# A change to a kernel

A Trainium2 kernel in raw Bass. Each change is traced through the code before it is run; then its result is given, and at the end why.

## The inputs

From the reference program:

~~~python
D_MODEL = 1024
BATCH = 1
SEQ = 256
DEPTH = 1
DEC_BATCH = 1
DEC_SEQ = 64
PAST_LEN = 256
CHUNK = 64
Q_BLOCK = 128
A_HEADS = 8
A_DH = 64
A_DV = 2 * A_DH
B_HEADS = 16
B_DH = 64
ROPE_THETA = 500000.0
ROPE_DIMS = A_DH // 4
N_GROUPS = 4
EXP_PER_GROUP = 8
N_EXPERTS = N_GROUPS * EXP_PER_GROUP
TOP_K = 2
D_EXPERT = 256
EPS = 1e-6
NEG_INF = -1e30
A_QW = 2 * A_HEADS * A_DH
A_KW = 2 * A_HEADS * A_DH
A_VW = A_HEADS * A_DV
B_W = B_HEADS * B_DH
IN_COLS = A_QW + A_KW + A_VW + 3 * B_W + 2 * D_MODEL
kernel_name = 'hybrid_diffattn_stickbreak_hmoe_stream_step'
_drawn_inputs = setup_inputs
def setup_inputs(seed: int = 0) -> dict:
    key = jax.random.key(seed)
    ks = jax.random.split(key, 32)
    f32 = jnp.float32
    def nrm(k, shape, scale):
        return jax.random.normal(k, shape, dtype=f32) * scale
    D = D_MODEL
    return {
        'x_prompt': nrm(ks[0], (BATCH, SEQ, D), 1.0),
        'x_sample': nrm(ks[1], (DEC_BATCH, DEC_SEQ, D), 1.0),
        'cache_a_k': nrm(ks[2], (DEPTH, DEC_BATCH, PAST_LEN, 2 * A_HEADS, A_DH), 1.0),
        'cache_a_v': nrm(ks[3], (DEPTH, DEC_BATCH, PAST_LEN, A_HEADS, A_DV), 1.0),
        'cache_b_k': nrm(ks[4], (DEPTH, DEC_BATCH, PAST_LEN, B_HEADS, B_DH), 1.0),
        'cache_b_v': nrm(ks[5], (DEPTH, DEC_BATCH, PAST_LEN, B_HEADS, B_DH), 1.0),
        'c_prompt': nrm(ks[6], (BATCH, D), 1.0),
        'c_sample': nrm(ks[7], (DEC_BATCH, D), 1.0),
        'norm1_g': 1.0 + nrm(ks[8], (DEPTH, D), 0.02),
        'norm2_g': 1.0 + nrm(ks[9], (DEPTH, D), 0.02),
        'w_ada': nrm(ks[10], (DEPTH, D, 6 * D), 0.5 * D ** -0.5),
        'b_ada': nrm(ks[11], (DEPTH, 6 * D), 0.02),
        'w_in': nrm(ks[12], (DEPTH, D, IN_COLS), D ** -0.5),
        'a_qnorm_g': 1.0 + nrm(ks[13], (DEPTH, A_DH), 0.02),
        'a_knorm_g': 1.0 + nrm(ks[14], (DEPTH, A_DH), 0.02),
        'a_lam_q1': nrm(ks[15], (DEPTH, A_DH), 0.1),
        'a_lam_k1': nrm(ks[16], (DEPTH, A_DH), 0.1),
        'a_lam_q2': nrm(ks[17], (DEPTH, A_DH), 0.1),
        'a_lam_k2': nrm(ks[18], (DEPTH, A_DH), 0.1),
        'a_subln_g': 1.0 + nrm(ks[19], (DEPTH, A_DV), 0.02),
        'w_oa': nrm(ks[20], (DEPTH, A_VW, D), A_VW ** -0.5),
        'w_ob': nrm(ks[21], (DEPTH, B_W, D), B_W ** -0.5),
        'w_out': nrm(ks[22], (DEPTH, D, D), D ** -0.5),
        'w_rg': nrm(ks[23], (DEPTH, D, N_GROUPS), D ** -0.5),
        'b_rg': nrm(ks[24], (DEPTH, N_GROUPS), 0.01),
        'w_re': nrm(ks[25], (DEPTH, D, N_EXPERTS), D ** -0.5),
        'b_re': nrm(ks[26], (DEPTH, N_EXPERTS), 0.01),
        'w1': nrm(ks[27], (DEPTH, N_EXPERTS, D, D_EXPERT), D ** -0.5),
        'w3': nrm(ks[28], (DEPTH, N_EXPERTS, D, D_EXPERT), D ** -0.5),
        'w2': nrm(ks[29], (DEPTH, N_EXPERTS, D_EXPERT, D), D_EXPERT ** -0.5),
    }
def setup_inputs(seed=0):
    import zlib
    import numpy as np
    out = dict(_drawn_inputs(seed))
    spreads = {}
    factors = {'cache_b_k': 7.11,
     'cache_b_v': 3.284,
     'norm1_g': 3.039,
     'norm2_g': 6.121,
     'a_qnorm_g': 8.0,
     'a_knorm_g': 2.926,
     'a_lam_q1': 7.977,
     'a_lam_k1': 8.0,
     'a_lam_q2': 8.0,
     'a_lam_k2': 8.0,
     'a_subln_g': 8.0,
     'b_rg': 8.0,
     'b_re': 8.0,
     'cache_a_k': 8.0,
     'cache_a_v': 8.0}
    for name, (base, spread) in spreads.items():
        noise = np.random.default_rng([zlib.crc32(name.encode()), seed]).standard_normal(out[name].shape)
        drawn = base * np.exp(spread * noise) if base else spread * noise
        out[name] = __import__('jax').numpy.asarray(drawn.astype(out[name].dtype))
    for name, factor in factors.items():
        out[name] = (out[name] * factor).astype(out[name].dtype)
    return out
~~~

## The kernel

This version passes the check below. Parts that the changes do not touch are left out, as marked.

~~~python
from contextlib import ExitStack
import numpy as np
import concourse.bass as bass
from concourse import mybir
P = 128
D = 1024
KD = D // P
SEQ, DEC, PAST = 256, 64, 256
TOK = SEQ + DEC
TILES = 3
PADDED = TILES * P
A_HEADS, B_PAIRS = 8, 8
# ... lines 13 to 20 left out
ADA_COLS = 256
UNIT = 3 * P
# ... lines 23 to 54 left out
def build(nc, t_in, t_out):
    g = t_in
    ctx = ExitStack()
    with ctx:
        def sem(name):
            return ctx.enter_context(nc.semaphore(name))
        top = nc.sbuf_base
        end = top + nc.sbuf_bytes_remaining
        def place(name, shape, dt, at):
            assert at + 4 * int(np.prod(shape[1:])) <= end, name
            return nc.alloc_sbuf_tensor_at(name, shape, dt, offset=at)
        cursor = [(top + 31) // 32 * 32]
        def take(name, shape, dt=F32):
            at = cursor[0]
            cursor[0] += (4 * int(np.prod(shape[1:])) + 31) // 32 * 32
            return place(name, shape, dt, at)
# ... lines 71 to 73 left out
        before = cst[:, C_LT:C_LT + P]
# ... lines 75 to 87 left out
        mod = take("mod", [P, 48, 2])
        gain1 = take("gain1", [P, KD, 2])
        gain2 = take("gain2", [P, KD, 2])
# ... lines 91 to 97 left out
        xnT = take("xnT", [P, KD, PADDED])
        hT_hi = take("hT_hi", [P, KD, PADDED], F32R)
        hT_lo = take("hT_lo", [P, KD, PADDED], F32R)
        oT_hi = take("oT_hi", [P, KD, TOK], F32R)
        oT_lo = take("oT_lo", [P, KD, TOK], F32R)
        hT_at = cursor[0] - 4 * (2 * KD * PADDED + 2 * KD * TOK)
        raw_at = cursor[0]
        raw = [take(f"raw{j}", [P, KD, UNIT]) for j in range(2)]
# ... lines 106 to 128 left out
        o_ss = take("o_ss", [P, 3])
        o_ln = take("o_ln", [P, 3])
# ... lines 131 to 136 stand in the diff
        b_kT = [take(f"b_kT{j}", [P, 640]) for j in range(2)]
        b_v = [take(f"b_v{j}", [P, TILES, P]) for j in range(2)]
# ... lines 139 to 144 left out
        b_end = cursor[0]
        sig = [place(f"sig{m}", [P, TOK], F32, attn_at + 4 * TOK * m) for m in range(2)]
        sig_r = [place(f"sig_r{m}", [P, TOK], F32, attn_at + 4 * TOK * (2 + m)) for m in range(2)]
        late = attn_at + 16 * TOK
        g1b = place("g1b", [P, 2, D], F32, late)
        wtmp = place("wtmp", [P, TILES, MIX_COLS], F32, late + 8192)
        cursor[0] = raw_at
# ... lines 152 to 154 left out
        cursor[0] = max(cursor[0], late + 8192 + 4 * TILES * MIX_COLS)
        moe_at = cursor[0]
        g2b = take("g2b", [P, 2, D])
        cursor[0] = hT_at
# ... lines 159 to 165 left out
        cursor[0] = moe_at + 8192
# ... lines 167 to 203 left out
        assert cursor[0] <= end, (cursor[0], end)
        ps = ctx.enter_context(nc.psum_tensor("ps", [P, 8, 512], F32))
        h2_dram = nc.dram_tensor("h2_rows", [PADDED, D], F32).ap()
        tab_dram = nc.dram_tensor("slot_table", [MAX_ROUNDS * SLOTS * EXPERTS, 3], F32).ap()
        y_dram = nc.dram_tensor("expert_rows", [1 + 2 * TOK, D], F32).ap()
        small_in = sem("small_in"); rows_in = sem("rows_in"); x_in = sem("x_in"); router_in = sem("router_in")
# ... lines 210 to 216 stand in the diff
        h_full = sem("h_full"); h_hi = sem("h_hi"); h_ready = sem("h_ready")
        split_hi = sem("split_hi"); split_done = sem("split_done"); unit_used = sem("unit_used")
# ... lines 219 to 236 left out
        b_c = sem("b_c"); b_w = sem("b_w"); b_wm = sem("b_wm"); b_o = sem("b_o"); b_ohi = sem("b_ohi"); b_olo = sem("b_olo")
# ... lines 238 to 241 left out
        h2_ready = sem("h2_ready"); r_T = sem("r_T"); r_rows = sem("r_rows");
# ... lines 243 to 260 left out
        S_A, S_MIXA, S_B, S_MIXB, S_OUT = 0, 8, 16, 24, 32
        w_in3 = g["w_in"].rearrange("(k p) n -> p k n", p=P)
        w_ada3 = g["w_ada"].rearrange("(k p) n -> p k n", p=P)
        prj3 = [g[n].rearrange("(k p) n -> p k n", p=P) for n in ("w_oa", "w_ob", "w_out")]
        def f32(ap):
            return ap.bitcast(F32)
        block = ctx.enter_context(nc.Block())
        @block.sync
        def _(sp):
            sp.dma_start(cst[:], g["shape_constants"]).then_inc(small_in, 16)
            sp.dma_start(vec_rows[64:72, :], g["c_prompt"].rearrange("a (k p) -> (a k) p", p=P)).then_inc(small_in, 16)
            sp.dma_start(vec_rows[72:80, :], g["c_sample"].rearrange("a (k p) -> (a k) p", p=P)).then_inc(small_in, 16)
# ... lines 273 to 284 stand in the diff
                sp.dma_start(lam_rows[:, n, :], g[name].partition_broadcast(P)).then_inc(rows_in, 16)
            for n in range(4):
# ... lines 287 to 289 left out
            sp.dma_start(rw[:, :, 4:36], g["w_re"].rearrange("(k p) n -> p k n", p=P)).then_inc(router_in, 16)
            sp.dma_start(rb[:, 0:4], g["b_rg"].rearrange("(a n) -> a n", a=1)).then_inc(router_in, 16)
# ... lines 292 to 303 stand in the diff
                sp.dma_start(kc[:], ks.rearrange("(t p) n -> p t n", p=P)[:, :, bass.ds(h * P, P)]).then_inc(s, 16)
                sp.dma_start(vc[:], vs.rearrange("(t p) n -> p t n", p=P)[:, :, bass.ds(h * P, P)]).then_inc(s, 16)
            def store(src_k, src_v, outs, h, s):
                kp, vp, kss, vss = outs
                for dst, src in ((kp, src_k), (vp, src_v)):
                    sp.dma_start(dst.rearrange("(t p) n -> p t n", p=P)[:, :, bass.ds(h * P, P)], src[:, 0:2, :]).then_inc(s, 16)
                for dst, src in ((kss, src_k), (vss, src_v)):
                    sp.dma_start(dst[:, bass.ds(h * P, P)], src[0:DEC, 2, :]).then_inc(s, 16)
# ... lines 312 to 316 left out
            def a_weights(h, j):
                sp.wait_ge(split_done, S_A + h + 1)
                load_unit(0, h + 2, j)
            def a_store(h, j):
# ... lines 321 to 347 stand in the diff
                    sp.wait_ge(small_in, 16)
                    sp.wait_ge(split_done, units)
                    load_prj(j, prj if j else w_in3[:, :, gate_col:gate_col + D], c)
            with sp.Fori(1, 4) as c:
                mix_loads(6 * D, prj3[0], S_MIXA, c)
            for j in range(2):
                sp.wait_ge(split_done, S_B - 1 + j)
                load_unit(3 * D, j, j)
            def b_iteration(p, j, load, first):
                if load:
                    sp.wait_ge(split_done, S_B + p + 1)
                    load_unit(3 * D, p + 2, j)
                if first:
                    sp.wait_ge(a_olo, A_HEADS)
                    sp.wait_ge(x_mix, 8)
                    sp.wait_ge(a_stored[j], 4 * 64)
                    sp.wait_ge(a_stored[1 - j], 4 * 64)
                else:
                    sp.wait_ge(b_tc, p - 1)
                    sp.wait_ge(b_o, p - 1)
                cache(b_kc[j], b_vc[j], g["cache_b_k"], g["cache_b_v"], p, b_cache[j])
# ... lines 369 to 373 left out
            b_iteration(0, 0, True, True)
            b_iteration(1, 1, True, True)
            b_store(0, 0)
            with sp.Fori(1, 3) as i:
                for j in range(2):
                    b_iteration(2 * i + j, j, True, False)
                    b_store(2 * i + j - 1, 1 - j)
# ... lines 381 to 395 stand in the diff
                sp.wait_ge(split_done, S_OUT - 1 + u)
                load_prj(u % 2, prj3[2], u)
# ... lines 398 to 402 left out
            sp.wait_ge(split_done, S_OUT + 4)
            sp.wait_ge(unit_used, S_OUT + 4)
# ... lines 405 to 407 left out
            with sp.Fori(0, count) as r:
                with sp.Fori(0, 8) as i:
# ... lines 410 to 421 left out
        def _(pe):
# ... lines 423 to 428 left out
            def mm(out, lhs, rhs, first, last=True):
                return nc.tensor.matmul(out, lhs, rhs, start=first, stop=last, skip_group_check=True)
            for s in e_T + e_h + e_y + ew_used:
                pe.nop().then_inc(s, 1)
# ... lines 433 to 458 stand in the diff
                if not first:
                    pe.wait_ge(a_staged, 3 * h - 2 + t)
                for k in range(KD):
                    sl = slice(t * P, (t + 1) * P)
                    last = mm3(ps[:, t, 0:UNIT], hT_hi[:, k, sl], hT_lo[:, k, sl], w_hi[j][:, k, :], w_lo[j][:, k, :],
# ... lines 464 to 468 left out
            def a_iteration(h, j, P_on, qk_on, s1_on, o_on, cache_value):
                jq = 1 - j
                if P_on:
                    proj_tile(h, j, 0, isinstance(h, int) and h == 0)
                if o_on:
# ... lines 474 to 479 left out
                    for t, pairs in ((0, ((0, v[:, 0, :]),)), (1, ((1, v[:, 0, :]), (2, v[:, 1, :]))),
                                     (2, ((3, vc[:, 0, :]), (4, vc[:, 1, :]), (5, v[:, 2, :])))):
                        for n, (blk, rhs) in enumerate(pairs):
                            last = mm(ps[:, 7, t * P:(t + 1) * P], aT[:, blk * P:(blk + 1) * P], rhs,
                                      n == 0, n == len(pairs) - 1)
                    last.then_inc(a_pv, 1)
                if s1_on:
                    pe.wait_ge(a_exp[0], h - 1)
                    for mp in range(2):
                        r = slice(64 * mp, 64 * mp + 64)
                        last = mm(ps[:, 5 + mp, 0:320], qkT[r, 256:384], qkT[r, 640:960], True)
                    last.then_inc(a_s[1], 1)
                if P_on:
                    proj_tile(h, j, 1, isinstance(h, int) and h == 0)
                if o_on:
                    l = h - 3
                    pe.wait_ge(a_on, l + 1)
# ... lines 497 to 502 stand in the diff
                    pe.wait_ge(a_cache[jq], cache_value)
                    st = stage[jq]
# ... lines 505 to 514 stand in the diff
                    pe.wait_ge(a_comb, 2 * h - 2)
                    if qk_on:
                        pe.wait_ge(a_qkT_act, h)
                        pe.wait_ge(a_qkT_dve, h)
                    elif o_on:
# ... lines 520 to 541 left out
            def mix(c, s0, first):
                for j, (rhs_hi, rhs_lo, done) in enumerate(((hT_hi, hT_lo, x_g), (oT_hi, oT_lo, x_o))):
                    pe.wait_ge(split_done, s0 + 2 * c + j + 1)
                    if not first:
                        pe.wait_ge(x_e if j == 0 else x_mix, first_mix[0] + 2 * c)
                    for m in range(2):
                        sl = slice(m * P, (m + 1) * P)
                        for k in range(KD):
                            last = mm3(ps[:, 2 * j + m, 0:TOK], w_hi[j][:, k, sl], w_lo[j][:, k, sl],
                                       rhs_hi[:, k, 0:TOK], rhs_lo[:, k, 0:TOK], k == 0, k == KD - 1)
                    last.then_inc(done, 1)
                    pe.drain()
                    pe.nop().then_inc(unit_used, 1)
# ... lines 555 to 560 left out
            def b_iteration(p, j, P_on, z_on, w_on, first, cache_value):
                jz = 1 - j
                if P_on:
                    pe.wait_ge(split_done, S_B + p + 1)
# ... lines 565 to 588 left out
                if z_on:
# ... lines 590 to 594 left out
                    if w_on:
                        pe.wait_ge(b_w, p - 1)
# ... lines 597 to 627 left out
                if z_on:
                    pe.wait_ge(b_spm, p)
                    for hh in range(2):
# ... lines 631 to 634 left out
                        mm(zs[:, 0:192], tri_neg, s, False)
                        mm(zs[:, 0:64], ones_neg[:], s[:, 64:128], False)
                        mm(zs[:, 0:64], ones_neg[:], s[:, 128:192], False)
                        last = mm(zs[:, 64:128], ones_neg[:], s[:, 128:192], False)
# ... lines 639 to 646 left out
            b_iteration(0, 0, True, False, False, True, 32)
            b_iteration(1, 1, True, True, False, False, 32)
            with pe.Fori(1, 4) as i:
                for j in range(2):
# ... lines 651 to 660 stand in the diff
            pe.wait_ge(b_v_out, 8)
            pe.wait_ge(b_k_out, 8)
            pe.wait_ge(b_tk_out, 8)
            pe.wait_ge(b_tc_out, 8)
            mix(0, S_MIXB, True)
            with pe.Fori(1, 4) as c:
                mix(c, S_MIXB, False)
            pe.wait_ge(x_mix, 16)
            for n, col in enumerate((16, 40)):
                for s in range(2):
                    if n:
                        pe.wait_ge(gb_ready, s + 1)
                    for k in range(KD):
                        last = mm(ps[:, 4 + 2 * s + k // 4, (k % 4) * P:(k % 4 + 1) * P],
                                  mod[:, col + k, s:s + 1].broadcast_to([P, P]), ident, k % 4 == 0)
                    last.then_inc(gb_done, 1)
            pe.wait_ge(m_ready, 1)
            for u in range(4):
                pe.wait_ge(split_done, S_OUT + u + 1)
                for t in range(TILES):
                    if u == 1 or u == 2 or u == 3:
                        pe.wait_ge(o_added, 3 * (u - 1) + t + 1)
                    for k in range(KD):
                        sl = slice(t * P, min((t + 1) * P, TOK))
# ... lines 685 to 690 left out
            pe.wait_ge(gb_ready, 4)
            for k in range(KD - 1):
# ... lines 693 to 699 stand in the diff
                    mm(ps[:, 1, t * 36:(t + 1) * 36], xnT[:, k, t * P:(t + 1) * P], rw[:, k, :], k == 0, False)
                last = mm(ps[:, 1, t * 36:(t + 1) * 36], ones[0:1, :], rb[:], False)
            last.then_inc(r_log, 1)
            for t in range(TILES):
                for half in range(2):
                    b = 2 + 2 * t + half if t < 2 else 6 + half
                    for k in range(4):
                        last = nc.tensor.transpose(ps[:, b, k * P:(k + 1) * P], xnT[:, 4 * half + k, t * P:(t + 1) * P], ident)
                    last.then_inc(r_T, 1)
            pe.wait_ge(r_M, 1)
            for t in range(TILES):
                for u in range(t):
                    mm(ps[:, 0, t * EXPERTS:(t + 1) * EXPERTS], ones[:], M[:, u, :], u == 0, False)
                mm(ps[:, 0, t * EXPERTS:(t + 1) * EXPERTS], before, M[:, t, :], t == 0)
            for t in range(TILES):
                last = mm(ps[:, 0, 3 * EXPERTS:4 * EXPERTS], ones[:], M[:, t, :], t == 0, t == 2)
# ... lines 716 to 768 left out
        def _(act):
            A = nc.scalar.activation
            nc.scalar.preload_act_table_set("natural_log_exp_and_others")
            act.wait_ge(small_in, 96)
            A(c_sig[64:80, :], vec_rows[64:80, :], ACT.Exp, scale=-1.0).then_inc(c_act, 1)
            def root(dst, tmp, src, n, done):
                A(tmp, src, ACT.Ln, bias=eps[:, 0:1], scale=1.0 / n)
                act.drain()
                A(dst, tmp, ACT.Exp, scale=-0.5).then_inc(done, 1)
            def norm_rows(scratch):
                for t in range(TILES):
                    A(scratch[:, t, :], x_sb[:, t, :], ACT.Square, accum_out=stat[:, t:t + 1])
                act.drain()
                root(rstd[:], stat_ln[:], stat[:], D, n_rstd)
            def norm_out(n0):
                for k in range(0, KD, 2):
                    act.wait_ge(n_T, n0 + k + 1)
                    A(xnT[:, k, :], ps[:, k, 0:PADDED], ACT.Copy).then_inc(n_out_a, 1)
# ... lines 787 to 790 left out
            A(lam_exp[:], lam_sum[:], ACT.Exp).then_inc(lam_act, 1)
            norm_out(0)
            def split(s, j, loaded):
                act.wait_ge(raw_loaded[j], loaded)
# ... lines 795 to 803 stand in the diff
                    act.wait_ge(a_staged, 3 * h)
                    if not (isinstance(h, int) and h == 1):
                        act.wait_ge(a_ss, h - 1)
                    A(sq[:], stage[jq][:, :, 0:256], ACT.Square).then_inc(a_sq, 1)
                    act.wait_ge(a_ss, h)
                    if not (isinstance(h, int) and h == 1):
                        act.wait_ge(a_scaled, h - 1)
                    root(rs[:], ss_ln[:], ss[:], 64, a_rs)
                if loaded is not None:
                    split(h + 1, jq, loaded)
                def stage_out(t):
# ... lines 815 to 820 left out
                    A(stage[j][:, t, :], ps[:, t, 0:UNIT], ACT.Copy).then_inc(a_staged, 1)
                if P_on:
                    stage_out(0)
                if o_on:
                    act.wait_ge(a_pv, h - 2)
                    A(osq[:], ps[:, 7, 0:PADDED].rearrange("p (t c) -> p t c", t=TILES), ACT.Square).then_inc(a_osq, 1)
# ... lines 827 to 836 left out
                if o_on:
                    act.wait_ge(a_oT, h - 2)
                    A(oT_hi[:, bass.ds(h - 3, 1), :].rearrange("p a n -> p (a n)"), ps[:, 4, 0:TOK], ACT.Copy,
                      scale=subln[:, 0:1]).then_inc(a_ohi, 1)
                if qk_on:
                    act.wait_ge(a_qkT, h)
                    A(qkT[:, 0:512], ps[:, 3, :], ACT.Copy).then_inc(a_qkT_act, 1)
                if P_on:
                    stage_out(2)
                if s1_on:
                    act.wait_ge(a_aT, h - 1)
                    A(aT[:, 0:512], ps[:, 3, :], ACT.Copy).then_inc(a_aT_act, 1)
                if qk_on:
                    act.wait_ge(a_max[0], h)
                    for mp in range(2):
                        for t, sl in ((0, slice(0, 128)), (1, slice(128, 384))):
                            last = A(probs[mp][:, sl], ps[:, 5 + mp, sl], ACT.Exp, bias=a_nmx[:, mp, t:t + 1],
# ... lines 854 to 865 stand in the diff
                    if not first:
                        act.wait_ge(x_mix, 2 * n0 + 2 * c - 1 + m)
                    A(sig[m][:], ps[:, m, 0:TOK], ACT.Exp, scale=-1.0).then_inc(x_e, 1)
                if next_loaded is not None:
# ... lines 870 to 880 stand in the diff
                    if not (isinstance(p, int) and p == 2):
                        act.wait_ge(b_o, p - 2)
                    A(z_w[0][:], ps[:, 4:6, 0:384], ACT.Exp)
                    A(z_w[1][:], ps[:, 6:8, 0:192], ACT.Exp).then_inc(b_w, 1)
                if P_on:
                    act.wait_ge(b_q, p + 1)
                    A(b_qT[j][:], ps[:, 0, 0:TOK], ACT.Copy, scale=0.125).then_inc(b_q_out, 1)
                if w_on:
                    act.wait_ge(b_o, p - 1)
                    A(oT_hi[:, bass.ds(p - 2, 1), :].rearrange("p a n -> p (a n)"), ps[:, 3, 0:TOK], ACT.Copy).then_inc(b_ohi, 1)
                if loaded is not None:
                    split(S_B + p + 1, 1 - j, loaded)
                if z_on:
                    act.wait_ge(b_z, p)
                    if w_on:
                        act.wait_ge(b_sp, p - 1)
                    A(z_na[0][:], ps[:, 4:6, 0:384], ACT.Abs)
                    A(z_na[1][:], ps[:, 6:8, 0:192], ACT.Abs)
                    act.drain()
                    for f in range(2):
                        A(z_na[f][:], z_na[f][:], ACT.Exp, scale=-1.0)
                    act.drain()
                    for f in range(2):
                        last = A(z_na[f][:], z_na[f][:], ACT.Ln, bias=1.0)
                    last.then_inc(b_l, 1)
                if P_on:
                    act.wait_ge(b_k, p + 1)
                    if w_on:
# ... lines 909 to 928 stand in the diff
            for s in range(2):
                act.wait_ge(gb_done, s + 3)
# ... lines 931 to 938 stand in the diff
            act.wait_ge(r_sub, 1)
            A(lsub[:], lsub[:], ACT.Exp).then_inc(r_exp, 1)
            for t in range(TILES):
                act.wait_ge(r_T, 2 * t + 1)
                A(h2tok[:, t, 0:512], ps[:, 2 + 2 * t, :], ACT.Copy).then_inc(r_rows, 1)
            act.wait_ge(r_e2, 1)
            A(e2[:], e2[:], ACT.Exp).then_inc(r_e2x, 1)
# ... lines 946 to 949 left out
            def columns_out(q, n2):
# ... lines 951 to 953 left out
                A(xgT[j][:], ps[:, j, :].rearrange("p (k s) -> p k s", k=KD), ACT.Copy).then_inc(e_xT[j], 1)
            def expo(q, n2):
# ... lines 956 to 958 left out
                A(h_e[j][:], ps[:, 2 + j, 0:2 * SLOTS], ACT.Exp, scale=-1.0).then_inc(e_exp[j], 1)
            def rows_out(q, n2, r, e):
# ... lines 961 to 963 left out
                A(y_sb[j][:, 0:512], ps[0:SLOTS, 4 + 2 * j, :], ACT.Copy,
                  scale=tab[:, bass.ds(e, 1), 2:3].rearrange("p a b -> p (a b)")).then_inc(e_out_a[j], 1)
# ... lines 966 to 982 left out
        def _(dve):
# ... lines 984 to 1000 left out
            def scale_rows(dst, n0):
                dve.wait_ge(n_rstd, n0)
                for t in range(TILES):
                    V.tensor_scalar(dst[:, t, :], x_sb[:, t, :], rstd[:, t:t + 1], None, ALU.mult).then_inc(n_scaled, 1)
            def norm_out(n0):
# ... lines 1006 to 1022 stand in the diff
                                       vec_cols[:, norm_at:norm_at + KD].unsqueeze(2).broadcast_to([P, KD, 2]),
                                       ALU.add, ALU.mult).then_inc(mod_ready, 1)
                dve.drain()
            scale_rows(xn, 1)
            dve.wait_ge(lam_act, 1)
            V.tensor_tensor(neg_lam[:], lam_exp[:, 1:2], lam_exp[:, 0:1], ALU.subtract)
# ... lines 1029 to 1043 stand in the diff
                V.tensor_scalar(a_rec[:, 1, parts[0][0]:parts[-1][0] + 1], a_rec[:, 1, parts[0][0]:parts[-1][0] + 1],
                                neg_lam[:, 0:1], None, ALU.mult)
# ... lines 1046 to 1052 left out
            def a_iteration(h, j, qk_on, s1_on, o_on, split_on):
# ... lines 1054 to 1077 left out
                if o_on:
                    dve.wait_ge(a_ohi, h - 2)
                    dst = lambda x: x[:, bass.ds(h - 3, 1), :].rearrange("p a n -> p (a n)")
                    V.scalar_tensor_tensor(dst(oT_lo), ps[:, 4, 0:TOK], subln[:, 0:1], f32(dst(oT_hi)),
                                           ALU.mult, ALU.subtract).then_inc(a_olo, 1)
# ... lines 1083 to 1108 left out
            def mix(c, s0, n0, split_next):
                for m in range(2):
                    n = 2 * n0 + 2 * c + m
                    dve.wait_ge(x_e, n + 1)
                    V.tensor_scalar(sig[m][:], sig[m][:], 1.0, None, ALU.add)
                    dve.drain()
                    V.reciprocal(sig_r[m][:], sig[m][:])
                dve.drain()
                dve.wait_ge(x_o, n0 + c + 1)
                for m in range(2):
                    dst = xnT[:, bass.ds(2 * c + m, 1), 0:TOK].rearrange("p a n -> p (a n)")
                    if n0:
                        V.tensor_tensor(sig_r[m][:], sig_r[m][:], ps[:, 2 + m, 0:TOK], ALU.mult)
                        dve.drain()
                        V.tensor_tensor(dst, dst, sig_r[m][:], ALU.add).then_inc(x_mix, 1)
                    else:
                        V.tensor_tensor(dst, sig_r[m][:], ps[:, 2 + m, 0:TOK], ALU.mult).then_inc(x_mix, 1)
                if split_next:
                    for j in range(2):
                        split(s0 + 2 * c + 2 + j, j)
            mix(0, S_MIXA, 0, True)
            with dve.Fori(1, 3) as c:
# ... lines 1131 to 1136 stand in the diff
                    dve.wait_ge(b_ohi, p - 1)
                    dst = lambda x: x[:, bass.ds(p - 2, 1), :].rearrange("p a n -> p (a n)")
                    V.tensor_tensor(dst(oT_lo), ps[:, 3, 0:TOK], f32(dst(oT_hi)), ALU.subtract).then_inc(b_olo, 1)
                if split_on:
                    split(S_B + p + 1, jz)
                if z_on:
                    dve.wait_ge(b_l, p)
                    if w_on:
                        dve.wait_ge(b_c, p - 1)
                    V.scalar_tensor_tensor(z_sp[0][:], ps[:, 4:6, 0:384], 0.0, z_na[0][:], ALU.max, ALU.add)
                    V.scalar_tensor_tensor(z_sp[1][:], ps[:, 6:8, 0:192], 0.0, z_na[1][:], ALU.max, ALU.add).then_inc(b_sp, 1)
                    dve.wait_ge(b_tk, p)
                    if store_k is not None:
                        dve.wait_ge(b_stored[jz], store_k)
                    V.tensor_copy(b_ktok[jz][:], ps[:, 2, 0:PADDED].rearrange("p (t c) -> p t c", t=TILES)).then_inc(b_tk_out, 1)
                if P_on:
                    dve.wait_ge(b_vp, p + 1)
                    if store_v is not None:
                        dve.wait_ge(b_stored[j], store_v)
                        dve.wait_ge(b_o, p - 1)
                    V.tensor_copy(b_v[j][:], ps[:, 0, 0:PADDED].rearrange("p (t c) -> p t c", t=TILES)).then_inc(b_v_out, 1)
                    dve.wait_ge(b_tc, p + 1)
                    V.tensor_copy(b_kT[j][:, 384:640], ps[:, 2, 0:256]).then_inc(b_tc_out, 1)
            b_iteration(0, 0, True, False, False, True, None, None)
            b_iteration(1, 1, True, True, False, True, None, None)
            with dve.Fori(1, 3) as i:
                for j in range(2):
                    b_iteration(2 * i + j, j, True, True, True, True, 64 * i, 64 * (i - 1 + j))
            for j in range(2):
# ... lines 1166 to 1173 stand in the diff
            with dve.Fori(1, 4) as c:
                mix(c, S_MIXB, 4, True)
            dve.wait_ge(m_hi, 1)
            V.tensor_tensor(oT_lo[:], xnT[:, :, 0:TOK], f32(oT_hi[:]), ALU.subtract).then_inc(m_ready, 1)
            for u in range(4):
                for t in range(TILES):
# ... lines 1180 to 1182 left out
                    sl = slice(u * MIX_COLS, (u + 1) * MIX_COLS)
# ... lines 1184 to 1186 left out
                if u < 2:
                    split(S_OUT + 2 + u, u)
# ... lines 1189 to 1195 stand in the diff
                return cst[:, a:a + n].unsqueeze(1).broadcast_to([P, TILES, n])
            def tt(out, a, b, op):
# ... lines 1198 to 1208 left out
            V.tensor_tensor(lsub[:], lg[:, :, 0:4], bc(gmax[:], 4), ALU.subtract).then_inc(r_sub, 1)
# ... lines 1210 to 1227 left out
            V.tensor_tensor(e2[:], m2[:], m1[:], ALU.subtract).then_inc(r_e2, 1)
# ... lines 1229 to 1281 left out
            def rows_out(q, n2, e):
# ... lines 1283 to 1285 left out
                V.tensor_scalar(y_sb[j][:, 512:1024], ps[0:SLOTS, 5 + 2 * j, :],
                                tab[:, bass.ds(e, 1), 2:3].rearrange("p a b -> p (a b)"), None, ALU.mult).then_inc(e_out_v[j], 1)
# ... lines 1288 to 1315 left out
        def _(pool):
# ... lines 1317 to 1360 left out
            def causal(bufs, done):
                for hh in range(2):
                    blocks = bufs[0][:, hh, :].rearrange("p (u c) -> p u c", c=P)[:, 0:3:2, :]
                    G.affine_select(out=blocks, in_=blocks, pattern=[[0, 2], [1, P]], compare_op=ALU.is_gt, fill=0.0,
                                    base=0, channel_multiplier=-1)
                blocks = bufs[1][:, :, P:P + DEC]
                G.affine_select(out=blocks, in_=blocks, pattern=[[0, 2], [1, DEC]], compare_op=ALU.is_gt, fill=0.0,
                                base=0, channel_multiplier=-1).then_inc(done, 1)
            pool.wait_ge(b_sp, 1)
            causal(z_sp, b_spm)
            with pool.Fori(1, 8) as m:
                pool.wait_ge(setup_done, 1)
                pool.wait_ge(b_w, m)
# ... lines 1374 to 1378 left out
            pool.wait_ge(b_w, 8)
# ... lines 1380 to 1395 left out
            def gather(q, n2, e):
# ... lines 1397 to 1400 left out
                G.tensor_copy(idx[j][:], tab_i[:, bass.ds(e, 1), 0:1].rearrange("p a b -> p (a b)")).then_inc(idx_ready[j], 1)
                pool.wait_ge(setup_done, 1)
                pool.wait_ge(idx_ready[j], copied)
                G.indirect_dma_start(xg[j][:], None, h2_dram, bass.IndirectOffsetOnAxis(ap=idx[j][:, 0:1], axis=0)).then_inc(gathered[j], 16)
            def scatter(q, n2, e):
# ... lines 1406 to 1411 left out
                G.tensor_copy(row_idx[j][:], tab_i[:, bass.ds(e, 1), 1:2].rearrange("p a b -> p (a b)")).then_inc(row_ready[j], 1)
# ... lines 1413 to 1415 left out
                G.indirect_dma_start(y_dram, bass.IndirectOffsetOnAxis(ap=row_idx[j][:, 0:1], axis=0), y_sb[j][:], None).then_inc(y_stored[j], 16)
# ... lines 1417 to 1426 left out
            with pool.Fori(0, rounds) as r:
                for j in range(2):
                    pool.wait_ge(y_stored[j], 256 * r + 16)
                pool.dma_start(tab[:], tab_dram.rearrange("(s e) a -> s e a", e=EXPERTS)[bass.ds(r * SLOTS, SLOTS)]).then_inc(tab_in, 16)
# ... lines 1431 to 1470 left out
~~~

## The check

Each version is built for the chip and then run in the instruction-level simulator with its race detector on. The run must end, and the outputs must be finite and agree with the reference within bounds. A version can fail by a data race, a semaphore race, a deadlock, NaN or inf, wrong values, a read of memory that it has not written, or a refusal by the build. The simulator fills memory that was never written with NaN and refuses most reads of bytes that still belong to an earlier tile.

## Change 1, to the kernel above

~~~diff
--- before.py
+++ after.py
@@ -131,6 +131,10 @@
         o_rs = take("o_rs", [P, 3])
         o_n = take("o_n", [P, TILES, P])
         a_end = cursor[0]
+        ada_buf = [place(f"ada_buf{n}", [P, KD, ADA_COLS], F32, hT_at + 4 * KD * ADA_COLS * n) for n in range(4)]
+        assert hT_at + 16 * KD * ADA_COLS <= raw_at
+        ada_late = [take(f"ada_late{n}", [P, KD, ADA_COLS]) for n in range(2)]
+        cursor[0] = a_end
         xn = place("xn", [P, TILES, D], F32, attn_at)
         cursor[0] = attn_at
         b_qT = [take(f"b_qT{j}", [P, TOK]) for j in range(2)]
@@ -210,7 +214,8 @@
         setup_done = sem("setup_done"); zero_ready = sem("zero_ready")
         c_act = sem("c_act"); c_dve = sem("c_dve"); vecT_done = sem("vecT_done"); vec_ready = sem("vec_ready")
         raw_loaded = [sem(f"raw_loaded{j}") for j in range(2)]
-        ada_used = sem("ada_used"); mod_ready = sem("mod_ready")
+        ada_in = [sem(f"ada_in{n}") for n in range(4)]; late_in = [sem(f"late_in{n}") for n in range(2)]
+        ada_used = sem("ada_used"); late_used = sem("late_used"); mod_ready = sem("mod_ready")
         lam_dve = sem("lam_dve"); lam_act = sem("lam_act")
         n_sq = sem("n_sq"); n_rstd = sem("n_rstd"); n_scaled = sem("n_scaled"); n_T = sem("n_T")
         n_out_a = sem("n_out_a"); n_out_v = sem("n_out_v")
@@ -273,12 +278,18 @@
             sp.dma_start(vec_rows[0:48, :], g["b_ada"].rearrange("(k p) -> k p", p=P)).then_inc(small_in, 16)
             sp.dma_start(vec_rows[48:56, :], g["norm1_g"].rearrange("(k p) -> k p", p=P)).then_inc(small_in, 16)
             sp.dma_start(vec_rows[56:64, :], g["norm2_g"].rearrange("(k p) -> k p", p=P)).then_inc(small_in, 16)
-            def load_ada(c, j, wait):
-                for s, v in wait:
-                    sp.wait_ge(s, v)
-                sp.dma_start(raw[j][:, :, 0:ADA_COLS], w_ada3[:, :, bass.ds(c * ADA_COLS, ADA_COLS)]).then_inc(raw_loaded[j], 48)
-            load_ada(0, 0, [])
-            load_ada(1, 1, [])
+            def load_unit(base, h, j):
+                for n in range(3):
+                    sp.dma_start(raw[j][:, :, n * P:(n + 1) * P],
+                                 w_in3[:, :, bass.ds(base + n * D + h * P, P)]).then_inc(raw_loaded[j], 16)
+            def load_ada(c):
+                sp.dma_start(ada_buf[c % 4][:], w_ada3[:, :, c * ADA_COLS:(c + 1) * ADA_COLS]).then_inc(ada_in[c % 4], 16)
+            def load_late(h, n):
+                if not (isinstance(h, int) and h == 0):
+                    sp.wait_ge(late_used, 2 * h + n - 1)
+                sp.dma_start(ada_late[n][:], w_ada3[:, :, bass.ds((8 + 2 * h + n) * ADA_COLS, ADA_COLS)]).then_inc(late_in[n], 16)
+            load_ada(0)
+            load_ada(1)
             sp.dma_start(x_sb[:, 0:2, :], g["x_prompt"][0].rearrange("(t p) d -> p t d", p=P)).then_inc(x_in, 16)
             sp.dma_start(x_sb[0:DEC, 2, :], g["x_sample"][0]).then_inc(x_in, 16)
             for n, name in enumerate(("a_lam_q1", "a_lam_k1", "a_lam_q2", "a_lam_k2")):
@@ -292,12 +303,13 @@
             sp.dma_start(rb[:, 4:36], g["b_re"].rearrange("(a n) -> a n", a=1)).then_inc(router_in, 16)
             sp.wait_ge(zero_ready, 1)
             sp.dma_start(tab_dram.rearrange("(p n) a -> p (n a)", p=P), zero[:]).then_inc(tab_zero, 16)
-            for c in range(2, 8):
-                load_ada(c, c % 2, [(ada_used, c - 1)])
-            def load_unit(base, h, j):
-                for n in range(3):
-                    sp.dma_start(raw[j][:, :, n * P:(n + 1) * P],
-                                 w_in3[:, :, bass.ds(base + n * D + h * P, P)]).then_inc(raw_loaded[j], 16)
+            load_ada(2)
+            load_ada(3)
+            load_unit(0, 0, 0)
+            for c in range(4, 8):
+                sp.wait_ge(ada_used, c - 3)
+                load_ada(c)
+            load_unit(0, 1, 1)
             def load_prj(j, src, c):
                 sp.dma_start(raw[j][:, :, 0:MIX_COLS], src[:, :, bass.ds(c * MIX_COLS, MIX_COLS)]).then_inc(raw_loaded[j], 48)
             def cache(kc, vc, ks, vs, h, s):
@@ -321,27 +333,31 @@
                 sp.wait_ge(a_roped, h + 1)
                 store(stage[j][:, :, P:2 * P], stage[j][:, :, 2 * P:3 * P],
                       [t_out[n] for n in ("a_k_prompt", "a_v_prompt", "a_k_sample", "a_v_sample")], h, a_stored[j])
-            sp.wait_ge(ada_used, 7)
-            load_unit(0, 0, 0)
-            sp.wait_ge(ada_used, 8)
-            load_unit(0, 1, 1)
             sp.wait_ge(n_T, KD)
             a_cache_load(0, 0, True)
             a_cache_load(1, 1, True)
             a_weights(0, 0)
             a_weights(1, 1)
             a_store(0, 0)
+            for n in range(2):
+                load_late(0, n)
             with sp.Fori(1, 3) as i:
                 for j in range(2):
                     a_weights(2 * i + j, j)
                     a_store(2 * i + j - 1, 1 - j)
                     a_cache_load(2 * i + j, j, False)
+                    for n in range(2):
+                        load_late(2 * i + j - 1, n)
             for j in range(2):
                 sp.wait_ge(split_done, S_A + 7 + j)
                 load_prj(j, prj3[0] if j else w_in3[:, :, 6 * D:7 * D], 0)
                 a_store(5 + j, 1 - j)
                 a_cache_load(6 + j, j, False)
+                for n in range(2):
+                    load_late(5 + j, n)
             a_store(7, 1)
+            for n in range(2):
+                load_late(7, n)
             def mix_loads(gate_col, prj, s0, c):
                 for j in range(2):
                     units = sp.to_reg(s0 + 2 * c - 1 + j)
@@ -381,15 +397,9 @@
             for j in range(2):
                 b_iteration(6 + j, j, False, False)
                 sp.wait_ge(split_done, S_B + 7 + j)
-                load_ada(8 + j, j, [])
+                load_prj(j, prj3[1] if j else w_in3[:, :, 7 * D:8 * D], 0)
                 b_store(5 + j, 1 - j)
             b_store(7, 1)
-            with sp.Fori(5, 12) as i:
-                for j in range(2):
-                    load_ada(2 * i + j, j, [(ada_used, 2 * i + j - 1)])
-            for j in range(2):
-                sp.wait_ge(ada_used, 23 + j)
-                load_prj(j, prj3[1] if j else w_in3[:, :, 7 * D:8 * D], 0)
             with sp.Fori(1, 4) as c:
                 mix_loads(7 * D, prj3[1], S_MIXB, c)
             for u in range(4):
@@ -433,26 +443,31 @@
             pe.wait_ge(c_dve, 1)
             nc.tensor.transpose(ps[:, 0, 0:80], vec_rows[:], ident[0:80, 0:80]).then_inc(vecT_done, 1)
             pe.wait_ge(vec_ready, 1)
-            def ada(c, j, value):
-                pe.wait_ge(raw_loaded[j], value)
+            def ada(buf, column, done):
                 for m in range(2):
                     for k in range(KD):
-                        last = mm(ps[:, 7, bass.ds((2 * c + m) * 2, 2)], raw[j][:, k, m * P:(m + 1) * P],
+                        last = mm(ps[:, 7, bass.ds(column + 2 * m, 2)], buf[:, k, m * P:(m + 1) * P],
                                   vec_cols[:, 64 + k:80:KD], k == 0, k == KD - 1)
-                last.then_inc(ada_used, 1)
-            with pe.Fori(0, 4) as i:
-                for j in range(2):
-                    ada(2 * i + j, j, 48 * (i + 1))
+                last.then_inc(done, 1)
             def rows_to_columns(src, k, b):
                 for t in range(TILES):
                     last = nc.tensor.transpose(ps[:, b, t * P:(t + 1) * P], src[:, t, k * P:(k + 1) * P], ident)
                 return last
+            def first_chunks(i):
+                for j in range(4):
+                    pe.wait_ge(ada_in[j], 16 * (i + 1))
+                    ada(ada_buf[j], 16 * i + 4 * j, ada_used)
+            first_chunks(0)
             pe.wait_ge(n_scaled, 3)
             for k in range(KD - 1):
                 rows_to_columns(xn, k, k).then_inc(n_T, 1)
             pe.wait_ge(n_out_a, 1)
             rows_to_columns(xn, KD - 1, 0).then_inc(n_T, 1)
-            pe.wait_ge(h_ready, 1)
+            first_chunks(1)
+            def ada_chunk(h, n):
+                pe.wait_ge(late_in[n], 16 * (h - 2))
+                ada(ada_late[n], 384 + 8 * (h - 3) + 4 * n, late_used)
+            pe.wait_ge(h_ready, 2)
             def proj_tile(h, j, t, first):
                 if t == 0:
                     pe.wait_ge(split_done, S_A + h + 1)
@@ -497,6 +512,7 @@
                     for t in range(TILES):
                         last = nc.tensor.transpose(ps[:, 4, t * P:(t + 1) * P], o_n[:, t, :], ident)
                     last.then_inc(a_oT, 1)
+                    ada_chunk(h, 0)
                 if qk_on:
                     m = h - 1
                     pe.wait_ge(a_roped, m + 1)
@@ -505,10 +521,13 @@
                     for n, src in enumerate((st[:, 0, 0:P], st[:, 1, 0:P], st[:, 2, 0:P], st[:, 0, P:2 * P])):
                         nc.tensor.transpose(ps[:, 3, n * P:(n + 1) * P], src, ident)
                     if o_on:
+                        ada_chunk(h, 1)
                         pe.wait_ge(a_olo, h - 2)
                     for n, src in enumerate((st[:, 1, P:2 * P], a_kc[jq][:, 0, :], a_kc[jq][:, 1, :], st[:, 2, P:2 * P])):
                         last = nc.tensor.transpose(ps[:, 4, n * P:(n + 1) * P], src, ident)
                     last.then_inc(a_qkT, 1)
+                elif o_on:
+                    ada_chunk(h, 1)
                 if P_on:
                     proj_tile(h, j, 2, isinstance(h, int) and h == 0)
                 if s1_on:
@@ -651,10 +670,6 @@
                     b_iteration(2 * i + j, j, True, True, True, False, 32 * (i + 1))
             b_iteration(8, 0, False, True, True, False, 0)
             b_iteration(9, 1, False, False, True, False, 0)
-            pe.wait_ge(b_w, 8)
-            with pe.Fori(4, 12) as i:
-                for j in range(2):
-                    ada(2 * i + j, j, 48 * (i + 13))
             pe.wait_ge(mod_ready, 2)
             first_mix[0] = 8
             pe.wait_ge(b_olo, 8)
@@ -693,7 +708,7 @@
                 rows_to_columns(xn2, k, k).then_inc(n_T, 1)
             pe.wait_ge(n_out_a, 5)
             rows_to_columns(xn2, KD - 1, 0).then_inc(n_T, 1)
-            pe.wait_ge(h2_ready, 1)
+            pe.wait_ge(h2_ready, 2)
             pe.wait_ge(router_in, 64)
             for t in range(TILES):
                 for k in range(KD):
@@ -795,9 +810,10 @@
                 if not (isinstance(s, int) and s < 2):
                     act.wait_ge(unit_used, s - 1)
                 A(w_hi[j][:], raw[j][:], ACT.Copy).then_inc(split_hi, 1)
-            act.wait_ge(h_full, 1)
-            A(hT_hi[:], xnT[:], ACT.Copy).then_inc(h_hi, 1)
-            split(0, 0, 48 * 5)
+            split(0, 0, 48)
+            for n in range(2):
+                act.wait_ge(h_full, n + 1)
+                A(hT_hi[:, 4 * n:4 * n + 4, :], xnT[:, 4 * n:4 * n + 4, :], ACT.Copy).then_inc(h_hi, 1)
             def a_iteration(h, j, P_on, qk_on, s1_on, o_on, loaded, store_value):
                 jq = 1 - j
                 if qk_on:
@@ -854,12 +870,12 @@
                                      accum_out=a_sum[:, mp, t:t + 1])
                     last.then_inc(a_exp[0], 1)
             for h in range(4):
-                a_iteration(h, h % 2, True, h >= 1, h >= 2, h >= 3, 48 * ((h + 9) // 2 + 1), 64 * (h // 2) if h >= 2 else None)
+                a_iteration(h, h % 2, True, h >= 1, h >= 2, h >= 3, 48 * ((h + 1) // 2 + 1), 64 * (h // 2) if h >= 2 else None)
             with act.Fori(2, 4) as i:
                 for j in range(2):
-                    a_iteration(2 * i + j, j, True, True, True, True, 48 * (i + 5 + j), 64 * i)
+                    a_iteration(2 * i + j, j, True, True, True, True, 48 * (i + 1 + j), 64 * i)
             for h in range(8, 11):
-                a_iteration(h, h % 2, False, h < 9, h < 10, True, 48 * 9 if h == 8 else None, None)
+                a_iteration(h, h % 2, False, h < 9, h < 10, True, 48 * 5 if h == 8 else None, None)
             def mix(c, s0, n0, next_loaded, first):
                 for m in range(2):
                     act.wait_ge(x_g, n0 + c + 1)
@@ -870,11 +886,11 @@
                     for j in range(2):
                         split(s0 + 2 * c + 2 + j, j, next_loaded)
             act.wait_ge(a_comb, 16)
-            mix(0, S_MIXA, 0, 48 * 10, True)
+            mix(0, S_MIXA, 0, 48 * 6, True)
             with act.Fori(1, 3) as c:
-                mix(c, S_MIXA, 0, 48 * (c + 10), False)
+                mix(c, S_MIXA, 0, 48 * (c + 6), False)
             mix(3, S_MIXA, 0, None, False)
-            split(S_B, 0, 48 * 13)
+            split(S_B, 0, 48 * 9)
             def b_iteration(p, j, P_on, z_on, w_on, loaded):
                 if w_on:
                     act.wait_ge(b_c, p - 1)
@@ -909,20 +925,20 @@
                         act.wait_ge(b_tk, p - 1)
                     A(b_kT[j][:, 0:TOK], ps[:, 1, 0:TOK], ACT.Copy).then_inc(b_k_out, 1)
             act.wait_ge(x_mix, 8)
-            b_iteration(0, 0, True, False, False, 48 * 13)
-            b_iteration(1, 1, True, True, False, 48 * 14)
+            b_iteration(0, 0, True, False, False, 48 * 9)
+            b_iteration(1, 1, True, True, False, 48 * 10)
             with act.Fori(1, 3) as i:
                 for j in range(2):
-                    b_iteration(2 * i + j, j, True, True, True, 48 * (i + 13 + j))
-            b_iteration(6, 0, True, True, True, 48 * 16)
+                    b_iteration(2 * i + j, j, True, True, True, 48 * (i + 9 + j))
+            b_iteration(6, 0, True, True, True, 48 * 12)
             b_iteration(7, 1, True, True, True, None)
             b_iteration(8, 0, False, True, True, None)
             b_iteration(9, 1, False, False, True, None)
-            split(S_MIXB, 0, 48 * 25)
-            split(S_MIXB + 1, 1, 48 * 25)
-            mix(0, S_MIXB, 4, 48 * 26, True)
+            split(S_MIXB, 0, 48 * 13)
+            split(S_MIXB + 1, 1, 48 * 13)
+            mix(0, S_MIXB, 4, 48 * 14, True)
             with act.Fori(1, 4) as c:
-                mix(c, S_MIXB, 4, 48 * (c + 26), False)
+                mix(c, S_MIXB, 4, 48 * (c + 14), False)
             for s in range(2):
                 act.wait_ge(gb_done, s + 1)
                 A(g1b[:, s, :], ps[:, 4 + 2 * s:6 + 2 * s, :], ACT.Copy).then_inc(gb_ready, 1)
@@ -931,8 +947,8 @@
                 A(g2b[:, s, :], ps[:, 4 + 2 * s:6 + 2 * s, :], ACT.Copy).then_inc(gb_ready, 1)
             act.wait_ge(x_mix, 16)
             A(oT_hi[:], xnT[:, :, 0:TOK], ACT.Copy).then_inc(m_hi, 1)
-            split(S_OUT + 2, 0, 48 * 30)
-            split(S_OUT + 3, 1, 48 * 30)
+            split(S_OUT + 2, 0, 48 * 18)
+            split(S_OUT + 3, 1, 48 * 18)
             act.wait_ge(o_added, 12)
             norm_rows(xn2)
             norm_out(8)
@@ -1006,17 +1022,18 @@
                 for k in range(1, KD, 2):
                     dve.wait_ge(n_T, n0 + k + 1)
                     V.tensor_copy(xnT[:, k, :], ps[:, 0 if k == KD - 1 else k, 0:PADDED]).then_inc(n_out_v, 1)
-            def modulate(gain, shift, n0):
+            def modulate(gain, shift, n0, done):
                 dve.wait_ge(n_out_a, n0)
                 dve.wait_ge(n_out_v, n0)
                 for k in range(KD):
                     for s, sl in ((0, slice(0, SEQ)), (1, slice(SEQ, TOK))):
                         last = V.tensor_scalar(xnT[:, k, sl], xnT[:, k, sl], gain[:, k, s:s + 1],
                                                mod[:, shift + k, s:s + 1], ALU.mult, ALU.add)
-                return last
-            def mod_columns(lo, hi, gain, scale_at, norm_at):
+                    if k % 4 == 3:
+                        last.then_inc(done, 1)
+            def mod_columns(lo, hi, column, gain, scale_at, norm_at):
                 n = hi - lo
-                V.tensor_tensor(mod[:, lo:hi, :], ps[:, 7, 2 * lo:2 * hi].rearrange("p (n s) -> p n s", s=2),
+                V.tensor_tensor(mod[:, lo:hi, :], ps[:, 7, column:column + 2 * n].rearrange("p (n s) -> p n s", s=2),
                                 vec_cols[:, lo:hi].unsqueeze(2).broadcast_to([P, n, 2]), ALU.add)
                 dve.drain()
                 V.scalar_tensor_tensor(gain[:], mod[:, scale_at:scale_at + KD, :], 1.0,
@@ -1029,15 +1046,17 @@
             dve.drain()
             V.tensor_scalar(neg_lam[:], neg_lam[:], -LAM_INIT, None, ALU.add)
             norm_out(0)
-            dve.wait_ge(ada_used, 8)
-            mod_columns(0, 16, gain1, 8, 48)
-            modulate(gain1, 0, 4).then_inc(h_full, 1)
-            dve.wait_ge(h_hi, 1)
-            V.tensor_tensor(hT_lo[:], xnT[:], f32(hT_hi[:]), ALU.subtract).then_inc(h_ready, 1)
             def split(s, j):
                 dve.wait_ge(split_hi, s + 1)
                 V.tensor_tensor(w_lo[j][:], raw[j][:], f32(w_hi[j][:]), ALU.subtract).then_inc(split_done, 1)
             split(0, 0)
+            dve.wait_ge(ada_used, 8)
+            mod_columns(0, 16, 0, gain1, 8, 48)
+            modulate(gain1, 0, 4, h_full)
+            for n in range(2):
+                ks = slice(4 * n, 4 * n + 4)
+                dve.wait_ge(h_hi, n + 1)
+                V.tensor_tensor(hT_lo[:, ks, :], xnT[:, ks, :], f32(hT_hi[:, ks, :]), ALU.subtract).then_inc(h_ready, 1)
             def combine(parts, f):
                 V.reciprocal(a_rec[:, :, parts[0][0]:parts[-1][0] + 1], a_sum[:, :, parts[0][0]:parts[-1][0] + 1])
                 dve.drain()
@@ -1131,6 +1150,8 @@
                 mix(c, S_MIXA, 0, True)
             mix(3, S_MIXA, 0, False)
             split(S_B, 0)
+            dve.wait_ge(late_used, 16)
+            mod_columns(16, 48, 384, gain2, 32, 56)
             def b_iteration(p, j, P_on, z_on, w_on, split_on, store_v, store_k):
                 jz = 1 - j
                 if w_on:
@@ -1166,8 +1187,6 @@
                 b_iteration(6 + j, j, True, True, True, j == 0, 64 * 3, 64 * (2 + j))
             b_iteration(8, 0, False, True, True, False, None, 64 * 3)
             b_iteration(9, 1, False, False, True, False, None, None)
-            dve.wait_ge(ada_used, 24)
-            mod_columns(16, 48, gain2, 32, 56)
             split(S_MIXB, 0)
             split(S_MIXB + 1, 1)
             mix(0, S_MIXB, 4, True)
@@ -1189,7 +1208,7 @@
             dve.drain()
             scale_rows(xn2, 2)
             norm_out(8)
-            modulate(gain2, 24, 8).then_inc(h2_ready, 1)
+            modulate(gain2, 24, 8, h2_ready)
             def bc(a, n):
                 return a.unsqueeze(len(a.shape)).broadcast_to(list(a.shape) + [n])
             def row(a, n):
~~~

### Trace

1. Hunks in order.
   - Layout: four `ada_buf` over `hT_at`, two `ada_late` past `a_end`.
   - Semaphores: adds `ada_in[4]`, `late_in[2]`, `late_used`.
   - SP: chunks 0 to 7 go to `ada_buf`, units 0 and 1 load early, chunks 8 to 23 go through `load_late` in the A phase, and the B-phase ada loads are replaced by `load_prj`.
   - PE: `first_chunks`, `ada_chunk` inside `a_iteration` on bank 7, the late ada loop and `b_w` wait removed, `h_ready` and `h2_ready` awaited at 2.
   - ACT: unit 0 split moved before `hT_hi`, which is written in halves; every raw count reduced.
   - DVE: `modulate` increments twice, `mod_columns` takes a column, and the second call moves before the B phase.

2. Addresses of `ada_buf`. Each is 8·256·4 = 8192 B, 32768 in all. The host region is 2·12288 + 2·10240 = 45056 B, so the assertion holds. Buffers 0 to 2 lie on `hT_hi`/`hT_lo`, and buffer 3 lies in `oT_hi`. Does ACT write `hT_hi` while PE still reads chunk 7? `A(hT_hi...)` waits `h_full`, which DVE raises after `dve.wait_ge(ada_used, 8)`. That count needs all eight chunks. `hT_lo` follows on the same DVE queue, and `oT_hi` is written much later.

3. Reuse of `ada_buf`. Chunk 4 waits `ada_used` 1 and chunk 7 waits 4, each being the previous user of that slot. PE waits 16 and then 32 on `ada_in[j]`. The second DMA is issued only after the first was awaited and consumed, so two fills never share a count.

4. Startup cycle? SP issues chunks 0 to 3 and unit 0 without needing PE. `first_chunks(0)` needs only these and `vec_ready`. Chunks 4 to 7 then load; `load_unit(0, 1, 1)` follows and `n_T` 8 is raised before `first_chunks(1)`. ACT's `split(0, 0, 48)` needs unit 0 alone, already issued, and DVE's `split(0, 0)` needs that ACT copy. No circle exists.

5. Halved conversion. `modulate` increments at k = 3 and k = 7, after both column ranges of that k. ACT's half n waits n+1 and copies exactly those four k. DVE waits `h_hi` n+1. PE waits `h_ready` 2, so both halves of both tensors exist. For the second norm `h2_ready` also receives two increments and PE waits 2.

6. Raw counts. raw[0] receives units 0, 2, 4, 6: 48 to 192; then the first mix load, 240. ACT at h = 0 awaits 48 on raw[1], at h = 3 awaits 144 on raw[0], at h = 7 (i = 3, j = 1) awaits 48·5, and at h = 8 awaits 240 on raw[1]. The three further A mix loads make 6, 7, 8. B units are 9 to 12: p = 5 awaits 48·12 on raw[0] for unit 6, and p = 6 the same on raw[1]. Mix B is 13 to 16, the out projection 17 and 18. ACT's constants agree, including c = 3 awaiting 17.

7. Late buffer reuse. Chunk 2h+n waits `late_used` 2h+n−1, which is the count once chunk 2(h−1)+n is finished. For h = 1 these are 1 and 2; for h = 7, 13 and 14. PE awaits `16 * (h - 2)`: 16 at h = 3, 128 at h = 10, matching eight fills per buffer. Weight columns end at chunk 23, hence 6144, inside `w_ada`.

8. Does SP hang on `late_used` before issuing something PE needs? `load_late(1, n)` needs PE's h = 3. Unit 3 came from `a_weights(1, 1)`, cache 2 was issued just before, and `a_store(1, 1)` supplies ACT's 64. In the middle, `load_late(4, n)` awaits 7 and 8, both from PE h = 6; unit 6 and cache 5 are already issued. `load_late(5, n)` needs PE h = 7, whose unit 7 came from `a_weights(5)`. ACT at h = 7 also needs the raw[0] mix load, issued before this wait. `load_late(6, n)` needs h = 8, for which cache 7 and the raw[1] mix load precede. `load_late(7, n)` needs h = 9, which has no projection. It releases h = 10.

9. Result columns. The first chunks use 16i + 4j + 2m, ending with 30 and 31; DVE reads 0 to 31. The late ones use 384 + 8(h−3) + 4n + 2m, ending at 447, and DVE reads 384 to 447. Chunk order matches mod columns 16 to 47.

10. Can A-phase PV work destroy those columns? PV writes `ps[:, 7, t * P:(t + 1) * P]`, columns 0 to 383. Its start flag clears bits of the whole bank but, by the Trainium skill's PSUM page, not the data. Each ada group of eight matmuls runs contiguously on PE, so no other start falls inside it.

11. Bank 7 collision in the A phase? ACT reads the bank for `osq`, and DVE uses the PV result for `o_n`. `ada_chunk(h, 0)` follows `pe.wait_ge(a_on, l + 1)` and the transposes of `o_n`; `ada_chunk(h, 1)` is later on PE. The exact DVE lines are left out, but that wait covers production of the completed `o_n` from that head's PV. The next PV is behind the chunks on PE.

12. Could a B-phase score write hit bank 7 while DVE reads it in the moved `mod_columns`? The first such write is in `b_iteration(1, ...)`, after `pe.wait_ge(split_done, S_B + p + 1)`, S_B + 2. That increment comes from DVE's split in B iteration 0, behind `mod_columns` and its drain. Iteration 0 on PE has z off. The read is therefore protected.

13. `ada_late` memory against later tenants. B cache loads wait `x_mix` 8 and `a_olo` 8; ACT waits `x_mix` 8; DVE waits `late_used` 16. `x_mix` follows PE's A mix, behind chunk 15. `sig` occupies only the first 5120 B of the attention area, below the two 4608 B stages plus the rest. First writes come after `a_store(0, 0)`. Places in the omitted layout lines cannot be checked; `place` asserts the end.

14. Removed waits. PE's `b_w` 8 guarded bank 7 for the late ada loop. Mix B writes banks 0 to 3, still behind `b_olo`, `b_v_out`, `b_k_out`, `b_tk_out`, `b_tc_out`. Banks 4 to 7 are next written after `x_mix` 16, which follows DVE's last `b_ohi` wait and therefore ACT's earlier exponentials. SP's removed `ada_used` waits guarded raw; `split_done` S_B+7+j now guards the same slots.

15. Operands: float32 SBUF weights, two-column moving operand, PSUM output with a two-column dynamic slice inside one bank, as the removed code also used. Seven semaphores are added; the total cannot be formed from printed lines.

16. No printed line yields a fault. The riskiest new access is DVE's read of bank 7 before phase B, closed by the `split_done` wait at B iteration 1. The remaining doubt is omitted layout. The forecast is that the version passes.

Verdict before the run: it passes the check (chance of passing: 84 in 100).

### Result

The version passed the check.

## Why change 1 passed

A near version failed with a data race:

~~~text
PsumBankConflict: PSUM bank conflict (core 0): PE WRITE(ps) and the earlier Activation READ(ps) both use PSUM bank 7, partitions 0-31, and nothing orders them: the earlier instruction is Activation instruction #51 and engine PE is only synchronized with Activation instructions through #45.
Prior Instruction I-3896 : ACT Activation wait:S[a_pv]>=1 out=[dt.float32@osq_107_set:[[384, 128], [1, 384]]] in=[dt.float32@ps_set+3584:[[4096, 128], [1, 384]], 0, 1, 0] func=ActivationFunctionType.Square  update:S[a_osq]++1
[cut]
~~~

From that version to this one:

~~~diff
--- before.py
+++ after.py
@@ -508,5 +508,4 @@
                     proj_tile(h, j, 1, isinstance(h, int) and h == 0)
                 if o_on:
-                    ada_chunk(h, 0)
                     l = h - 3
                     pe.wait_ge(a_on, l + 1)
@@ -514,4 +513,5 @@
                         last = nc.tensor.transpose(ps[:, 4, t * P:(t + 1) * P], o_n[:, t, :], ident)
                     last.then_inc(a_oT, 1)
+                    ada_chunk(h, 0)
                 if qk_on:
                     m = h - 1
~~~

The weakest place is PSUM bank 7 during the A phase. PV fills columns 0 to 383, ACT reads them with `A(osq[:], ps[:, 7, 0:PADDED]...`, and the new `ada_chunk` writes columns 384 to 447 of the same bank. Disjoint columns do not help. The PSUM skill page says two engines must be kept apart per bank and quadrant, and the message applies the same rule to bank 7, partitions 0-31.

In this version `ada_chunk(h, 0)` stands after `pe.wait_ge(a_on, l + 1)` and the transposes. `a_on` marks the finished `o_n`, whose scaling evidently depends on the Square sums, so ACT's read is over by then. The DVE lines of that chain are left out; the pass agrees with it.

The near version put `ada_chunk(h, 0)` before that wait. Its message names the pair: a PE write to `ps` and Activation I-3896, the Square waiting `S[a_pv]>=1`, input `ps_set+3584` (7·512, bank 7), output `osq_107_set`. PE was synchronized with Activation only through #45, and the read is #51. `late_in` orders only the weight DMA, so nothing held PE back from ACT's read.

On a chip. No chip run of this version is shown, and a pass in the simulator leaves that open.

The trace in hindsight. The forecast was right. Step 11 decided it: it names ACT's `osq` read and the `a_on` wait that stands before both chunks. It argued that the wait covers "production of the completed `o_n`" and left the link from `osq` to `o_n` unstated; that link lies in left-out lines.

Step 13 is false in "`sig` occupies only the first 5120 B": two `sig` buffers of 1280 B make 2560 B, and 5120 B is reached only with `sig_r`. Its stage sizes rested on left-out lines.

Step 16 ranked the DVE read before phase B as riskiest; the near run shows the `osq` read was closer. That DVE read is rightly closed in step 12.

The pass settles the open layout doubt of step 13 and the semaphore total of step 15 for the build and simulator.

To carry over. When new matmuls are put into spare columns of a PSUM bank and quadrant that another engine reads, check that PE has waited on something that shows every such earlier read finished, not only the reads of the same columns. The place of the new call relative to that wait decides the case.
